# A change to a kernel

A Trainium2 kernel in Tile for eight cores. Each change is traced through the code before it is run; then its result is given, and at the end why.

## The inputs

From the reference program:

~~~python
D_MODEL = 1024
BATCH = 1
SEQ = 256
DEPTH = 2
D_MIX = D_MODEL
HG_HEADS = 4
HG_WIDTH = D_MIX // 4
HG_HEAD_DIM = HG_WIDTH // HG_HEADS
HG_KEY_DIM = 64
HG_CHUNK = 16
LRU_WIDTH = D_MIX // 4
LRU_BLOCKS = 4
LRU_BLOCK_DIM = LRU_WIDTH // LRU_BLOCKS
CONV_WIDTH = 4
LRU_C = 8.0
DA_WIDTH = D_MIX - HG_WIDTH - LRU_WIDTH
DA_HEADS = 4
DA_HEAD_DIM = DA_WIDTH // (2 * DA_HEADS)
Q_BLOCK = 128
D_FF = 3584
N_EXPERTS = 8
TOP_K = 2
N_DENSE = (DEPTH + 1) // 2
N_MOE = DEPTH // 2
DN_ALPHA = (2.0 * DEPTH) ** 0.25
DN_BETA = (8.0 * DEPTH) ** -0.25
EPS = 1e-5
PROJ_SIZES = (HG_HEADS * HG_KEY_DIM, HG_HEADS * HG_KEY_DIM, HG_WIDTH, HG_WIDTH,
              LRU_WIDTH, LRU_WIDTH, DA_WIDTH, DA_WIDTH, DA_WIDTH)
PROJ_SPLITS = tuple(sum(PROJ_SIZES[:i + 1]) for i in range(len(PROJ_SIZES) - 1))
D_PROJ = sum(PROJ_SIZES)
kernel_name = 'hybrid_hgrn2_rglru_diffattn_moe_deepnorm'
~~~

The reference program's inputs, by name, type and shape, before any split over the cores:

~~~text
x: bfloat16 [1, 256, 1024]
w_in: bfloat16 [2, 1024, 3072]
w_out: bfloat16 [2, 1024, 1024]
hg_lb_logits: bfloat16 [2, 256]
hg_norm_g: bfloat16 [2, 256]
lru_conv_w: bfloat16 [2, 4, 256]
lru_conv_b: bfloat16 [2, 256]
lru_wa: bfloat16 [2, 4, 64, 64]
lru_ba: bfloat16 [2, 256]
lru_wx: bfloat16 [2, 4, 64, 64]
lru_bx: bfloat16 [2, 256]
lru_lambda: bfloat16 [2, 256]
da_lq1: bfloat16 [2, 64]
da_lk1: bfloat16 [2, 64]
da_lq2: bfloat16 [2, 64]
da_lk2: bfloat16 [2, 64]
da_norm_g: bfloat16 [2, 512]
ln1_g: bfloat16 [2, 1024]
ln1_b: bfloat16 [2, 1024]
ln2_g: bfloat16 [2, 1024]
ln2_b: bfloat16 [2, 1024]
ffn_wg: bfloat16 [1, 1024, 3584]
ffn_wu: bfloat16 [1, 1024, 3584]
ffn_wd: bfloat16 [1, 3584, 1024]
router_w: bfloat16 [1, 1024, 8]
moe_wg: bfloat16 [1, 8, 1024, 3584]
moe_wu: bfloat16 [1, 8, 1024, 3584]
moe_wd: bfloat16 [1, 8, 3584, 1024]
~~~

## The kernel

This version passes the check below. Parts that the changes do not touch are left out, as marked.

~~~python
import math
import ml_dtypes
import numpy as np
import concourse.bass as bass
from concourse import mybir
from concourse.dve_ops import TENSOR_MUL_SAT
BF = mybir.dt.bfloat16
F32 = mybir.dt.float32
ACT = mybir.ActivationFunctionType
ALU = mybir.AluOpType
AX = mybir.AxisListType
GROUPS = [list(range(8))]
ALPHA = float((2.0 * 2) ** 0.25)
EPS = 1e-5
EMAX = 2.0 ** 60
H4 = ("core_b", "hbm")
ALL8 = ("core_a", "core_b", "hbm")
def input_shard_spec():
    return {
        "hg_lb_logits": (None, H4),
        "hg_norm_g": (None, H4),
        "lru_conv_w": (None, None, H4),
        "lru_conv_b": (None, H4),
        "lru_wa": (None, H4, None, None),
        "lru_ba": (None, H4),
        "lru_wx": (None, H4, None, None),
        "lru_bx": (None, H4),
        "lru_lambda": (None, H4),
        "da_norm_g": (None, H4),
# ... lines 30 to 38 stand in the diff
    mats, masks = [], []
    for L in (64, 32, 16, 8, 4, 2, 1):
        A = np.zeros((128, 128), np.float32)
        M = np.zeros((128, 128), np.float32)
        for t in range(128):
            blk = t // (2 * L) * 2 * L
            mid = blk + L
            if t >= mid:
                A[mid:t + 1, t] = 1.0
                M[blk:mid, t] = 1.0
            else:
                A[t + 1:mid, t] = 1.0
        mats.append(A)
        masks.append(M)
    pre_q = (u[:, None] <= u[None, :]).astype(np.float32)
    pre_k = (u[:, None] > u[None, :]).astype(np.float32)
    return mats, masks, pre_q, pre_k
def _const_tables():
    bf = ml_dtypes.bfloat16
    mats, masks, pre_q, pre_k = _level_tables()
    ident = np.eye(128, dtype=np.float32)
    upper = (np.arange(128)[:, None] < np.arange(128)[None, :]).astype(np.float32)
    iota = np.broadcast_to(np.arange(256, dtype=np.float32) - 256.0, (128, 256))
    q = np.arange(128)[:, None]
    k = np.arange(128)[None, :]
    causal = np.where(k <= q, 0.0, -1e30)
    keep = np.concatenate([ident, upper, iota, np.zeros((128, 128)), causal], axis=1)
    mix = np.concatenate(mats[:4] + [pre_k] + mats[4:] + [pre_q, masks[3], ident] + masks[4:], axis=1)
    return keep.astype(bf), mix.astype(bf)
def kernel(tc, ins, outs):
    nc = tc.nc
    out = outs[0]
    V, S, G, T = nc.vector, nc.scalar, nc.gpsimd, nc.tensor
# ... lines 72 to 75 left out
    pid = nc.partition_id()
    hh = pid % 4
    role = pid // 4
    rh = (pid // 4) * (pid % 4)
# ... lines 80 to 83 left out
    with st:
        cst = st.enter_context(tc.sbuf_pool(name="cst", bufs=1))
        moew = st.enter_context(tc.sbuf_pool(name="moew", bufs=1))
        wts = st.enter_context(tc.sbuf_pool(name="wts", bufs=1))
        act = st.enter_context(tc.sbuf_pool(name="act", bufs=1))
        st.enter_context(tc.manual_schedule(engines={ET.PE, ET.Activation, ET.DVE, ET.SP}))
        psum_box = [None]
        def ps(shape, dtype=F32, name="ps"):
            return psum_box[0].tile(shape, dtype, tag="ps", name=name)
        BLK = 14336
        OFF_FG, OFF_FU, OFF_FD, OFF_WO, OFF_WI, OFF_TBL = 0, 7168, 14336, 22528, 30720, 43008
        dmas = []
        gate = [None]
        def load(dst, src, lag=None):
            d = nc.sync.dma_start(out=dst, in_=src)
            if gate[0] is not None:
                tc.add_manual_dep(d.ins, gate[0].ins.name, SYNC, reason="exchange before bulk loads")
                gate[0] = None
            if lag and len(dmas) >= lag:
                tc.add_manual_dep(d.ins, dmas[-lag].ins.name, SYNC, reason="bounded queue")
            dmas.append(d)
            return d
        def w_in_tile(l):
            return wts.tile([128, 8, 704], BF, name=f"w_in{l}", offset=OFF_WI)
        def w_in_load(w, l, which, lag=None):
            src = ins["w_in"][l].rearrange("(k p) c -> p k c", p=128)
            plan = {
                "A": (64, 256 + 64 * hh + 1792 * role + 64 * rh, 128),
                "B": (192, 512 + 64 * hh + 1024 * role + 64 * rh, 128),
                "C": (384, 64 * hh + 2560 * role + 64 * rh, 128),
                "D": (576, 768 + 64 * hh + 256 * role, 64),
                "E": (640, 1280 + 64 * hh, 64),
            }
            for c in which:
                dst, off, n = plan[c]
                load(w[:, :, dst:dst + n], src[:, :, bass.ds(off, n)], lag)
        def w_in_dup(w, eng, dsts=(0, 512, 320)):
            for dst in dsts:
                eng.tensor_copy(w[:, :, dst:dst + 64], w[:, :, dst + 64:dst + 128])
        def w_out_load(l, lag=None):
            w = wts.tile([128, 2, 1024], BF, name=f"w_out{l}", offset=OFF_WO + 4096 * l)
            src = ins["w_out"][l]
            load(w[:, 0, :], src[bass.ds(64 * hh + 512 * role + 64 * rh, 128), :], lag)
            load(w[:, 1, :], src[bass.ds(64 * hh + 256, 128), :], lag)
            return w
        xin = moew.tile([128, 2, 1024], BF, name="xin", offset=7 * BLK)
        com = cst.tile([128, 768], BF, name="com")
        S.dma_start(out=com[:, 0:128], in_=keep_d[:, 0:128])
        load(xin[:, 0, :], ins["x"][0, 0:128, :])
        load(xin[:, 1, :], ins["x"][0, 128:256, :])
        mixt = wts.tile([128, 1792], BF, name="mixt", offset=OFF_TBL)
        w_in = [w_in_tile(0), None]
        w_in_load(w_in[0], 0, "ABD")
        load(com[:, 128:768], keep_d[:, 128:768])
        load(mixt[:, 0:1152], mix_d[:, 0:1152])
# ... lines 139 to 141 left out
        ident = com[:, 0:128]
        upper = com[:, 128:256]
        iota = com[:, 256:512]
# ... lines 145 to 153 left out
        onesf = cst.tile([128, 128], F32, name="onesf")
# ... lines 155 to 174 left out
        q.dma_start(out=rows[32:40, 0:64], in_=ins["lru_conv_w"][:, :, :].rearrange("l j c -> (l j) c"))
        q.dma_start(out=rows[40:42, 0:64], in_=ins["lru_conv_b"][:, :])
        q2.dma_start(out=rows[0:2, 0:64], in_=ins["lru_ba"][:, :])
        q2.dma_start(out=rows[0:2, 64:128], in_=ins["lru_bx"][:, :])
        q2.dma_start(out=rows[2:4, 0:64], in_=ins["lru_lambda"][:, :])
        q.dma_start(out=rows[42:44, 0:64], in_=ins["hg_lb_logits"][:, :])
        q.dma_start(out=gwt[0:64, :, 0:64], in_=ins["lru_wa"][:, 0].rearrange("l i j -> i l j"))
        q.dma_start(out=gwt[64:128, :, 64:128], in_=ins["lru_wx"][:, 0].rearrange("l i j -> i l j"))
        q2.dma_start(out=rows[4:6, :], in_=ins["da_norm_g"][:, :])
        q2.dma_start(out=rows[6:8, 0:64], in_=ins["hg_norm_g"][:, :])
        for i, n in enumerate(("da_lq1", "da_lk1", "da_lq2", "da_lk2")):
            q.dma_start(out=rows[8 + 2 * i:10 + 2 * i, 0:64], in_=ins[n][:, :])
        for i, n in enumerate(("ln1_g", "ln1_b", "ln2_g", "ln2_b")):
            q.dma_start(out=rowl[16 * i:16 * i + 16, :], in_=ins[n][:, :].rearrange("l (t c) -> (l t) c", c=128))
        q.dma_start(out=rw[:], in_=ins["router_w"][0].rearrange("(k p) e -> p k e", p=128))
        nc.gpsimd.dma_start(out=lbl[:], in_=ins["hg_lb_logits"][:, :].unsqueeze(0).broadcast_to([128, 2, 64]))
        ag = act.tile([128, 2, 8, 128], BF, name="ag")
        agh = [ag[:, i].rearrange("p s (k t) -> p s k t", k=4) for i in range(2)]
        def gathered(k):
            return agh[k // 4][:, :, k % 4, :]
        x2 = act.tile([128, 2, 8, 128], BF, name="x2")
        psum_cm = tc.psum_pool(name="psA", bufs=8)
        psum_box[0] = psum_cm.__enter__()
        def warm(n):
            pw_ = ps([128, 256], name="warm")
            for _ in range(n):
# ... lines 201 to 204 left out
        for h in range(2):
            for g in range(2):
                pt = ps([128, 4, 128], BF, name="xT")
                for j in range(4):
                    kt = g * 4 + j
                    T.transpose(pt[:, j, :], xin[:, h, kt * 128:(kt + 1) * 128], ident)
                if g == 0:
                    V.tensor_copy(x2[:, h, 0:4, :], pt[:])
                else:
                    S.copy(x2[:, h, 4:8, :], pt[:])
        def split():
            for i in range(2):
                for h in range(2):
                    dst = x2[:, h, 4 * i:4 * i + 4].rearrange("p k (s t) -> p k s t", s=4)
                    src = agh[i][:, 4 * h:4 * h + 4].rearrange("p s k t -> p k s t")
                    if i == 0 and h == 1:
                        S.copy(dst, src)
                    else:
                        V.tensor_copy(dst, src)
        xo = act.tile([128, 256], F32, name="xo")
        V.tensor_copy(xo[:].rearrange("p (a k t) -> p a k t", a=1, k=8), x2[:, bass.ds(role, 1), :, bass.ds(hh * 32, 32)])
# ... lines 226 to 233 left out
        def col(i, p0=0, p1=128):
            return cols[p0:p1, i:i + 1]
        def conv_diag(l):
            for j in range(4):
                V.tensor_scalar(wdiag[l][:, j, :], ident, col(32 + 4 * l + j), None, ALU.mult)
        def param_cols():
            V.tensor_copy(rows[32:44, 64:128], rows[32:44, 0:64])
            prow = ps([128, 128], BF, name="prow")
            T.transpose(prow[:], rows[:], ident)
            V.tensor_copy(cols[:], prow[:, 0:48])
        def params_rest():
            for l in range(2):
                li = 0.8 - 0.6 * math.exp(-0.3 * l)
                V.tensor_tensor(prm[:, 8 + l:9 + l], tl[:, 6 + l:7 + l], tl[:, 4 + l:5 + l], ALU.subtract)
                V.tensor_scalar(prm[:, 8 + l:9 + l], prm[:, 8 + l:9 + l], -li, None, ALU.add)
                V.tensor_scalar(prm[:, 10 + l:11 + l], cols[:, 4 + l:5 + l], 1.0 - li, None, ALU.mult)
        def late_params():
            V.tensor_tensor(tl[:, 2:3], cols[:, 43:44], cols[:, 42:43], ALU.subtract)
            V.tensor_tensor(lb[:], lbl[:, 0, :], lbl[:, 1, :], ALU.subtract)
            S.activation(tl[:, 2:3], tl[:, 2:3], ACT.Exp)
            S.activation(lb[:], lb[:], ACT.Exp)
            V.tensor_scalar(tl[:, 2:3], tl[:, 2:3], EMAX, None, ALU.min)
            conv_diag(1)
            S.activation(tl[:, 2:3], tl[:, 2:3], ACT.Ln, bias=1.0)
            V.tensor_scalar(lb[:], lb[:], 1.0, EMAX, ALU.add, ALU.min)
            V.reciprocal(lb[:], lb[:])
            prow = ps([128, 128], BF, name="prow")
            T.transpose(prow[:], rowl[:], ident)
            V.tensor_copy(lnc[:], prow[:, 0:64])
            V.tensor_scalar(prm[:, 6:7], tl[:, 2:3], -1.0, None, ALU.mult)
        LAG = 4
        fgu = wts.tile([128, 8, 2, 448], BF, name="fgu", offset=OFF_FG)
        fgh = moew.tile([128, 8, 2, 64], BF, name="fgh", offset=6 * BLK + 2048)
        fwd = wts.tile([128, 4, 1024], BF, name="fwd", offset=OFF_FD)
        def load_ffn():
            for i, n in enumerate(("ffn_wg", "ffn_wu")):
                src = ins[n][0].rearrange("(k p) f -> p k f", p=128)
                for k2 in range(4):
                    load(fgu[:, 2 * k2:2 * k2 + 2, i, :], src[:, 2 * k2:2 * k2 + 2, :], LAG)
                G.tensor_copy(fgh[:, :, i, :], fgu[:, :, i, 0:64])
            src = ins["ffn_wd"][0]
            G.memset(fwd[0:64, 3, :], 0.0)
# ... lines 276 to 301 stand in the diff
            for _ in range(n):
                next(chunks)
        def exchange(pieces, **how):
            n = len(pieces)
            with tc.collective(replica_groups=GROUPS, shared_outs=[d for d, _ in pieces], sems=n + 1) as cc:
                mine = cc.sems[n]
                incs = []
                for i, (dst, src) in enumerate(pieces):
                    incs.append(cc.remote_dma_broadcast_einops(dst, src, remote_sem=cc.sems[i], local_sem=mine, **how))
                    gate[0] = cc.last_trigger
                cc.wait_inc(mine, n * nc.gpsimd.remote_dma_broadcast_local_sem_inc,
                            acquire_for_writing=[s_ for _, s_ in pieces], block_collective=True)
                for i, (dst, _) in enumerate(pieces):
                    cc.wait_inc(cc.sems[i], incs[i], acquire=[dst])
        def a2a(dst, src):
            exchange([(dst[:, q], src[:, q]) for q in range(4)], rearrange="R p S c -> S p R c")
        def allgather(dst, srcs):
            exchange([(dst[:, i], srcs[i][:]) for i in range(2)], repeat="R p c -> S p R c")
        def new_psum(name, bufs=8):
            nonlocal psum_cm
            psum_cm.__exit__(None, None, None)
            psum_cm = tc.psum_pool(name=name, bufs=bufs)
            psum_box[0] = psum_cm.__enter__()
        def pack(send, quarter, src, eng):
            dst = send[:, quarter].rearrange("p s (k t) -> p k s t", k=2)
            s_ = src.rearrange("p k (s t) -> p k s t", s=8)
            if eng == 0:
                V.tensor_copy(dst, s_)
            else:
                S.copy(dst, s_)
        def mixer(l, pool, send):
            W = w_in[l]
            f_ = [pool.tile([128, 256], F32, name=f"f{i}") for i in range(7)]
            b_ = [pool.tile([128, n], BF, name=f"b{i}") for i, n in enumerate((1024, 1024, 1024, 256, 264, 256, 256, 128, 512))]
            OT = pool.tile([128, 256], BF, name="OT")
            mx = pool.tile([128, 8], F32, name="mx")
            M = act.tile([128, 8, 256], BF, tag="recv", name="scr")[:].rearrange("p a b -> p (a b)")
            if l == 0:
                def mv(k):
                    return x2[:, :, k, :]
# ... lines 342 to 348 left out
            def proj(name, c0, n):
                p_ = ps([n, 256], name=name)
                for k in range(8):
                    T.matmul(ov(p_[:]), W[:, k, c0:c0 + n], mv(k), start=(k == 0), stop=(k == 7))
                return p_
            def tokens(name, cols_of):
                p_ = ps([128, 2, 128], name=name)
                for h in range(2):
                    for k in range(8):
                        rhs = cols_of(k)
                        o_ = p_[:, h, :] if len(rhs.shape) == 2 else p_[:, h, :].rearrange("p (a c) -> p a c", a=2)
                        T.matmul(o_, x2[:, h, k, :], rhs, start=(k == 0), stop=(k == 7))
                return p_
            def project_out(parts):
                for g in range(4):
                    p_ = ps([128, 2, 256], name="pwo")
                    for j in range(2):
                        d = (2 * g + j) * 128
                        for n, (w, o) in enumerate(parts):
                            T.matmul(p_[:, j, :], w[:, d:d + 128], o, start=(n == 0), stop=(n == len(parts) - 1))
                    pack(send, g, p_[:], g % 2)
            with tc.If(pid < 4) as arm:
                ek, e1, eq, eg, gt, rs = (f_[i] for i in range(6))
                E, QE, KE = ([b_[i][:, 512 * b:512 * b + 512].rearrange("p (s t) -> p s t", s=4) for b in range(2)] for i in range(3))
                kk, nv, qq, sq = b_[3], b_[4], b_[5], b_[6]
                nl = nv[:, 0:128].rearrange("p (h c) -> p h c", h=2)
                vi = nv[:, 128:256].rearrange("p (h c) -> p h c", h=2)
# ... lines 376 to 381 left out
                S.activation(e1v[:, 0], ptm[:, :, 0:64], ACT.Exp, scale=-1.0)
# ... lines 383 to 386 left out
                else:
                    V.tensor_tensor(e1v[:, 1], e1v[:, 0], lb[:].unsqueeze(1).broadcast_to([128, 2, 64]), ALU.mult)
                    S.activation(e1[:], e1[:], ACT.Ln, bias=1.0)
                    V.tensor_tensor(nl, e1v[:, 0], e1v[:, 1], ALU.subtract)
# ... lines 391 to 398 left out
                for b in range(2):
                    p_ = ps([128, 512], name="pD")
                    T.matmul(p_[0:64, :], nl[:, b, :], a_low, start=True, stop=True)
# ... lines 402 to 432 left out
                for b in range(2):
                    s_ = ps([128, 4, 128], name="slv")
# ... lines 435 to 476 left out
            with arm.Else():
# ... lines 478 to 536 left out
                plg = proj("plg", 640, 64)
# ... lines 538 to 594 left out
        def reduce_ln(send, n, l, res_, waits, loads=None, last=False):
            recv = act.tile([128, 4, 8, 64], BF, tag="recv", name="recv")
# ... lines 597 to 606 left out
            y = act.tile([128, 256], F32, tag="y", bufs=2, name="y")
            y3 = y[:].rearrange("p (k t) -> p k t", k=8)
            pst = ps([128, 64], name="pst")
# ... lines 610 to 612 left out
            for q, p_ in enumerate(quarters):
                for r in range(8):
                    T.matmul(p_[:], ident, recv[:, q, r, :], start=False, stop=(r == 7))
                pq = p_[:].rearrange("p (k t) -> p k t", k=2)
                V.tensor_copy(yb[:, 2 * q:2 * q + 2, 0, :], pq)
                V.tensor_tensor(yb[:, 2 * q:2 * q + 2, 1, :], yb[:, 2 * q:2 * q + 2, 0, :], yb[:, 2 * q:2 * q + 2, 0, :], ALU.mult)
                S.copy(y3[:, 2 * q:2 * q + 2, :], pq)
# ... lines 620 to 624 left out
            warm(20 if last else 36)
            m2 = act.tile([128, 32], F32, tag="m2", bufs=2, name="m2")
            mean = act.tile([128, 32], F32, tag="mean", bufs=2, name="mean")
            bc = mean[:].unsqueeze(1).broadcast_to([128, 4, 32])
            V.tensor_copy(mean[:], pst[:, 0:32])
            V.tensor_tensor(m2[:], mean[:], mean[:], ALU.mult)
            V.tensor_tensor(y3[:, 0:4, :], y3[:, 0:4, :], bc, ALU.subtract)
            V.tensor_tensor(m2[:], pst[:, 32:64], m2[:], ALU.subtract)
            V.tensor_tensor(y3[:, 4:8, :], y3[:, 4:8, :], bc, ALU.subtract)
            V.tensor_scalar(m2[:], m2[:], 0.0, None, ALU.max)
            S.activation(m2[:], m2[:], ACT.Ln, bias=epsc[:])
            prs = ps([128, 32], name="prs")
            S.activation(prs[:], m2[:], ACT.Exp, scale=-0.5)
            gi = 32 * (n - 1) + 8 * l
            bi = gi + 16
            gb = lnc[:, gi:gi + 8].unsqueeze(2).broadcast_to([128, 8, 32])
            bb = lnc[:, bi:bi + 8].unsqueeze(2).broadcast_to([128, 8, 32])
            V.tensor_tensor(y3, y3, gb, ALU.mult)
            xn = [act.tile([128, 128], BF, tag=f"xn{i}", name=f"xn{i}") for i in range(2)]
            halves = [slice(0, 4), slice(4, 8)]
            for k in halves:
                V.tensor_tensor(y3[:, k, :], y3[:, k, :], prs[:].unsqueeze(1).broadcast_to([128, 4, 32]), ALU.mult)
            for i, k in enumerate(halves):
                V.tensor_tensor(xn[i][:].rearrange("p (k t) -> p k t", k=4), y3[:, k, :], bb[:, k, :], ALU.add)
            if not last:
                V.tensor_tensor(y3, y3, bb, ALU.add)
            return xn, None if last else residual(y)
        def ffn(pool, send):
            def tile7(out_, w):
                for k in range(8):
                    T.matmul(out_.rearrange("p (s t) -> p s t", s=8), w(k), gathered(k), start=(k == 0), stop=(k == 7))
            h_ = [pool.tile([128, 256], BF, name=f"fh{c}") for c in range(4)]
            e = [pool.tile([128, 256], F32, name=f"fe{c}") for c in range(4)]
            V.memset(h_[3][0:64, :], 0.0)
            gu = ps([128, 256], name="gu")
            tile7(gu[:], lambda k: fgh[:, k].rearrange("p a c -> p (a c)"))
            S.activation(e[3][64:128, :], gu[0:64, :], ACT.Silu)
            V.tensor_tensor(h_[3][64:128, :], gu[64:128, :], e[3][64:128, :], ALU.mult)
            for c in range(3):
                gu = ps([128, 2, 256], name="gu")
                for i in range(2):
                    tile7(gu[:, i, :], lambda k: fgu[:, k, i, 64 + 128 * c:192 + 128 * c])
                S.activation(e[c][:], gu[:, 0, :], ACT.Silu)
                V.tensor_tensor(h_[c][:], gu[:, 1, :], e[c][:], ALU.mult)
            S.preload_act_table_set("natural_log_exp_and_others")
            for g in range(4):
                pdn = ps([128, 2, 256], name="pdn")
                for j in range(2):
                    d = (2 * g + j) * 128
                    for n, c in enumerate((3, 0, 1, 2)):
                        T.matmul(pdn[:, j, :], fwd[:, c, d:d + 128], h_[c][:], start=(n == 0), stop=(n == 3))
                pack(send, g, pdn[:], g % 2)
        def new_send():
            return act.tile([128, 4, 8, 64], BF, tag="send", name="send")
        xo = residual(xo)
        load_ffn()
        pump(6)
        send = new_send()
        with tc.sbuf_pool(name="mx0", bufs=1) as pool:
            mixer(0, pool, send)
        w_in[1] = w_in_tile(1)
        def first_window():
            pump(6)
            late_params()
        xn, xo = reduce_ln(send, 1, 0, xo, (12, 0), first_window)
        S.preload_act_table_set("silu_and_others")
        allgather(ag[:], xn)
        w_in_load(w_in[1], 1, "ABCDE", LAG)
        w_out.append(w_out_load(1, LAG))
        pump(9)
        send = new_send()
        with tc.sbuf_pool(name="ffn", bufs=1) as pool:
            ffn(pool, send)
        xn, xo = reduce_ln(send, 2, 0, xo, (1, 7), lambda: pump(6))
        allgather(ag[:], xn)
        S.preload_act_table_set("exp_and_others")
        w_in_dup(w_in[1], V)
        split()
        pump(20)
        send = new_send()
        with tc.sbuf_pool(name="mx1", bufs=1) as pool:
# ... lines 706 to 712 stand in the diff
            plg = ps([128, 2, 8], name="plg")
            for h in range(2):
                for k in range(8):
                    T.matmul(plg[:, h, :], x2[:, h, k, :], rw[:, k, :], start=(k == 0), stop=(k == 7))
            warm(3)
            xt = act.tile([128, 2, 1024], BF, tag="recv", name="xt")
# ... lines 719 to 730 stand in the diff
                ptx.append(ps([128, 1024], BF, name="ptx"))
# ... lines 732 to 779 stand in the diff
                for h in range(2):
                    V.tensor_scalar(Ps[e][:, h, :], iota, pos[:, h, e:e + 1], None, ALU.is_equal)
            onehot(0)
# ... lines 783 to 804 stand in the diff
                for g in range(4):
                    pgx = ps([128, 2, 256], name="pgx")
                    for j in range(2):
                        k = 2 * g + j
                        for h in range(2):
                            T.matmul(shp(pgx[:, j, :], rT["n", e]), xt[:, h, 128 * k:128 * k + 128], shp(P[:, h, :], rT["n", e]),
                                     start=(h == 0), stop=(h == 1))
                    dst = xg[:, 2 * g:2 * g + 2, :]
                    if g % 2:
# ... lines 814 to 905 stand in the diff
        res = moew.tile([32, 2, 8, 512], BF, name="res", offset=2 * BLK)
        fin = []
        for i in range(2):
            fin.append(moew.tile([32, 512], BF, name=f"fin{i}", offset=BLK + 1024 * i))
            pfin = ps([32, 512], BF, name="pfin")
            for k in range(4):
                T.transpose(pfin[:, 128 * k:128 * k + 128], xn[i][:, 32 * k:32 * k + 32], ident)
            if i:
                S.copy(fin[i][:], pfin[:])
            else:
                V.tensor_copy(fin[i][:], pfin[:])
        allgather(res[:], fin)
        rows_out = out[0].rearrange("(r p) (i c) -> i p r c", p=32, i=2)
        for i in range(2):
            nc.sync.dma_start(out=rows_out[i], in_=res[:, i])
        psum_cm.__exit__(None, None, None)
~~~

## The check

Each version is built for the chip and then run in the instruction-level simulator with its race detector on. The run must end, and the outputs must be finite and agree with the reference within bounds. A version can fail by a data race, a semaphore race, a deadlock, NaN or inf, wrong values, a read of memory that it has not written, or a refusal by the build. The simulator fills memory that was never written with NaN and refuses most reads of bytes that still belong to an earlier tile. Tile gives a tile its slot at its first write; tiles of one tag take their slots in the order in which the code first writes them, while other ready work may be reordered; a deadlock over slots is found when the kernel is built.

## Change 1, to the kernel above

~~~diff
--- before.py
+++ after.py
@@ -30,9 +30,9 @@
         "ffn_wg": (None, None, ALL8),
         "ffn_wu": (None, None, ALL8),
         "ffn_wd": (None, ALL8, None),
-        "moe_wg": (None, ("core_a", "core_b"), None, "hbm"),
-        "moe_wu": (None, ("core_a", "core_b"), None, "hbm"),
-        "moe_wd": (None, ("core_a", "core_b"), "hbm", None),
+        "moe_wg": (None, "core_a", None, H4),
+        "moe_wu": (None, "core_a", None, H4),
+        "moe_wd": (None, "core_a", H4, None),
     }
 def _level_tables():
     u = np.arange(128)
@@ -276,26 +276,20 @@
             load(fwd[64:128, 3, :], src[0:64, :], LAG)
             for c in range(3):
                 load(fwd[:, c, :], src[64 + 128 * c:192 + 128 * c, :], LAG)
-        place = {("g", 0): 0, ("u", 0): 1, ("d", 0): 2, ("g", 1): 3, ("u", 1): 4, ("d", 1): 0}
         mw = {}
-        def block_tile(kind, e):
-            b = place[kind, e]
-            pool, off = (moew, 2 * BLK * b) if b < 4 else (wts, 0)
-            if kind == "d":
-                t_ = pool.tile([128, 14, 1024], BF, name=f"m{kind}{e}", offset=off)
-                src = ins["moe_wd"][0, e].rearrange("(c p) d -> p c d", p=128)
-                cuts = [(c, slice(0, 1024)) for c in range(14)]
-            else:
-                t_ = pool.tile([128, 8, 1792], BF, name=f"m{kind}{e}", offset=off)
-                src = ins["moe_wg" if kind == "g" else "moe_wu"][0, e].rearrange("(k p) f -> p k f", p=128)
-                cuts = [(k, slice(896 * i, 896 * i + 896)) for k in range(8) for i in range(2)]
-            mw[kind, e] = t_
-            return t_, src, cuts
         def moe_chunks():
-            for kind, e in (("g", 0), ("u", 0), ("d", 0), ("g", 1), ("u", 1), ("d", 1)):
-                t_, src, cuts = block_tile(kind, e)
-                for k, f in cuts:
-                    load(t_[:, k, f], src[:, k, f], LAG)
+            blocks = [(kind, e) for e in range(4) for kind in "gud"]
+            for i, (kind, e) in enumerate(blocks):
+                pool, b = (moew, i) if i < 8 else (wts, i - 8) if i < 10 else (moew, i - 10)
+                if kind == "d":
+                    t_ = pool.tile([128, 7, 1024], BF, name=f"m{kind}{e}", offset=BLK * b)
+                    src = ins["moe_wd"][0, e].rearrange("(c p) d -> p c d", p=128)
+                else:
+                    t_ = pool.tile([128, 8, 896], BF, name=f"m{kind}{e}", offset=BLK * b)
+                    src = ins["moe_wg" if kind == "g" else "moe_wu"][0, e].rearrange("(k p) f -> p k f", p=128)
+                mw[kind, e] = t_
+                for k in range(7 if kind == "d" else 8):
+                    load(t_[:, k, :], src[:, k, :], LAG)
                     yield kind, e
         chunks = moe_chunks()
         def pump(n):
@@ -706,7 +700,7 @@
             mixer(1, pool, send)
         xn, xo = reduce_ln(send, 1, 1, xo, (10, 0), lambda: pump(7))
         allgather(ag[:], xn)
-        pump(78 - 54)
+        pump(77 - 54)
         split()
         new_psum("psM", 4)
         with tc.sbuf_pool(name="moe", bufs=1) as pool, tc.psum_pool(name="psAcc", bufs=1) as psacc:
@@ -719,12 +713,12 @@
             m8 = pool.tile([128, 2, 8], F32, name="m8")
             for h in range(2):
                 V.max(m8[:, h, :], plg[:, h, :])
-            mine = plg[:, :, bass.ds((pid // 2) * 2, 2)]
-            selb = pool.tile([128, 2, 2], BF, name="selb")
-            V.tensor_tensor(selb[:], mine, m8[:, :, 1:2].broadcast_to([128, 2, 2]), ALU.is_ge)
-            lo = pool.tile([128, 2, 3], F32, name="lo")
-            V.tensor_tensor(lo[:, :, 0:2], mine, m8[:, :, 0:1].broadcast_to([128, 2, 2]), ALU.subtract)
-            V.tensor_tensor(lo[:, :, 2:3], m8[:, :, 1:2], m8[:, :, 0:1], ALU.subtract)
+            mine = plg[:, :, bass.ds(role * 4, 4)]
+            selb = pool.tile([128, 2, 4], BF, name="selb")
+            V.tensor_tensor(selb[:], mine, m8[:, :, 1:2].broadcast_to([128, 2, 4]), ALU.is_ge)
+            lo = pool.tile([128, 2, 5], F32, name="lo")
+            V.tensor_tensor(lo[:, :, 0:4], mine, m8[:, :, 0:1].broadcast_to([128, 2, 4]), ALU.subtract)
+            V.tensor_tensor(lo[:, :, 4:5], m8[:, :, 1:2], m8[:, :, 0:1], ALU.subtract)
             S.activation(lo[:], lo[:], ACT.Exp)
             ptx = []
             for h in range(2):
@@ -732,48 +726,66 @@
                 for k in range(8):
                     T.transpose(ptx[h][:, 128 * k:128 * k + 128], x2[:, h, k, :], ident)
                 if h == 0:
-                    ppos = ps([128, 3, 2], name="ppos")
+                    ppos = ps([128, 3, 4], name="ppos")
                     T.matmul(ppos[:, 2, :], onesb[:], selb[:, 0, :], start=True, stop=False)
                     T.matmul(ppos[:, 2, :], onesb[:], selb[:, 1, :], start=False, stop=True)
                     T.matmul(ppos[:, 0, :], upper, selb[:, 0, :], start=True, stop=True)
                     T.matmul(ppos[:, 1, :], onesb[:], selb[:, 0, :], start=True, stop=False)
                     T.matmul(ppos[:, 1, :], upper, selb[:, 1, :], start=False, stop=True)
             warm(5)
-            cnt = pool.tile([128, 2], mybir.dt.int32, name="cnt")
-            V.tensor_scalar(cnt[:], ppos[:, 2, :], 1.0, None, ALU.max)
-            pos = pool.tile([128, 2, 2], F32, name="pos")
+            cnt = pool.tile([128, 7], mybir.dt.int32, name="cnt")
+            V.tensor_scalar(cnt[:, 0:4], ppos[:, 2, :], 1.0, None, ALU.max)
+            pos = pool.tile([128, 2, 4], F32, name="pos")
             V.scalar_tensor_tensor(pos[:], selb[:], -256.0, ppos[:, 0:2, :], ALU.mult, ALU.add)
             S.copy(xt[:, 0, :], ptx[0][:])
             S.preload_act_table_set("silu_and_others")
-            rT, rS, rV = {}, {}, {}
-            counts = {}
-            def load_count(eng, e):
-                counts[e] = eng.value_load(cnt[0:1, e:e + 1], min_val=1, max_val=256)
-            def set_shapes(eng, out_, e, pats, which):
-                for i in which:
-                    key, pat = pats[i]
-                    s_ = eng.shape_register(len(pats) * e + i)
-                    eng.move_shape([s_], [[f(counts[e]) for f in pat]])
-                    out_[key, e] = s_
-            def one(r_):
-                return (1, r_)
-            def full(n):
-                return lambda r_: (1, (r_ - 1) // 128 * (n - 1) + 1)
-            pair, pad = [lambda r_: (256, 2), one], [lambda r_: (264, 2), one]
-            pats_T = (("n", [one]), ("n2", [full(256)]), ("nt", [full(128)]))
-            pats_S = (("pair", pair), ("pad", pad))
-            pats_V = (("pair", pair), ("pad", pad), ("nt", [lambda r_: (128, 4), full(128)]))
+            rT, rS, rV, offs = {}, {}, {}, {}
+            def value(eng, i, lo_, hi):
+                return eng.value_load(cnt[0:1, i:i + 1], min_val=lo_, max_val=hi)
+            def set_shape(eng, out_, key, pat):
+                s_ = eng.shape_register(len(out_))
+                eng.move_shape([s_], [pat])
+                out_[key] = s_
             def count(e):
-                for eng, out_, pats in ((S, rS, pats_S), (V, rV, pats_V)):
-                    load_count(eng, e)
-                    set_shapes(eng, out_, e, pats, range(len(pats)))
-            def count_pe(e, step):
-                if step == 0:
-                    load_count(T, e)
-                else:
-                    set_shapes(T, rT, e, pats_T, [step - 1])
-            def shp(ap, r):
-                return ap.shape_from_register(r)
+                for eng, out_ in ((S, rS), (V, rV)):
+                    n = value(eng, e, 1, 256)
+                    set_shape(eng, out_, ("one", e), [(1, n)])
+                    set_shape(eng, out_, ("pair", e), [(256, 2), (1, n)])
+            def offset(e):
+                for eng, key in ((S, "S"), (V, "V")):
+                    offs[key, e] = value(eng, 3 + e, 0, 512)
+            def pe_registers():
+                for e in range(4):
+                    n = value(T, e, 1, 256)
+                    yield
+                    set_shape(T, rT, ("n", e), [(1, n)])
+                    yield
+                    if e == 3:
+                        for w in (128, 256):
+                            set_shape(T, rT, (w, "B", 1), [(1, (n - 1) // 128 * (w - 1) + 1)])
+                            yield
+                n = value(T, 6, 1, 512)
+                yield
+                for tile in (1, 2, 3):
+                    for w in (128, 256):
+                        set_shape(T, rT, (w, "A", tile), [(1, reach(n, tile) * (w - 1) + 1)])
+                        yield
+            def reach(n, tile):
+                q_ = (n - 1) // 128
+                return q_ // tile if tile > 1 else (q_ + 2) // 3
+            def late_registers():
+                n = value(V, 3, 1, 256)
+                set_shape(V, rV, ("nt", "B", 1), [(128, 4), (1, (n - 1) // 128 * 127 + 1)])
+                for eng, out_ in ((S, rS), (V, rV)):
+                    n = value(eng, 6, 1, 512)
+                    for tile in ((1,) if eng is S else (1, 2, 3)):
+                        set_shape(eng, out_, ("nt", "A", tile), [(128, 4), (1, reach(n, tile) * 127 + 1)])
+            def shp(ap, r_):
+                return ap.shape_from_register(r_)
+            steps = pe_registers()
+            def step(n=1):
+                for _ in range(n):
+                    next(steps, None)
             Ps = {}
             def onehot(e):
                 Ps[e] = pool.tile([128, 2, 256], BF, tag="P", bufs=2, name="P")
@@ -783,22 +795,59 @@
             V.tensor_copy(xt[:, 1, :], ptx[1][:])
             acc = [psacc.tile([128, 2, 256], F32, name=f"acc{g}") for g in range(4)]
             count(0)
-            for step in range(4):
-                count_pe(0, step)
+            step(2)
             cw = pool.tile([128, 2, 1], F32, name="cw")
-            cwb = pool.tile([128, 2, 2, 2], BF, name="cwb")
-            def combine():
-                V.tensor_scalar(cw[:], lo[:, :, 2:3], 1.0, None, ALU.add)
+            csum = pool.tile([128, 4], F32, name="csum")
+            nv = pool.tile([128, 2, 8], F32, name="nv")
+            nm = pool.tile([128, 2, 8], F32, name="nm")
+            vv = pool.tile([128, 2, 2, 2], F32, name="vv")
+            eq = pool.tile([128, 2, 3], F32, name="eq")
+            wab = pool.tile([128, 2, 2], F32, name="wab")
+            PW = pool.tile([128, 2, 768], BF, name="PW")
+            PT = pool.tile([128, 6, 256], BF, name="PT")
+            tmp = pool.tile([128, 256], BF, name="tmp")
+            def dense():
+                V.tensor_copy(csum[:], ppos[:, 2, :])
+                V.tensor_tensor_scan(csum[:], onesf[:, 0:4], csum[:], 0.0, ALU.mult, ALU.add)
+                V.tensor_scalar(cnt[:, 4:6], csum[:, 0:2], 512.0, None, ALU.min)
+                V.tensor_scalar(cnt[:, 6:7], csum[:, 2:3], 1.0, 512.0, ALU.max, ALU.min)
+                V.memset(nv[:], -4096.0)
+                V.scalar_tensor_tensor(nv[:, :, 0:3], selb[:, :, 0:3], 1024.0, ppos[:, 0:2, 0:3], ALU.mult, ALU.subtract)
+                V.tensor_tensor(nv[:, :, 1:3], nv[:, :, 1:3], csum[:, 0:2].unsqueeze(1).broadcast_to([128, 2, 2]), ALU.subtract)
+                V.tensor_scalar(cw[:], lo[:, :, 4:5], 1.0, None, ALU.add)
                 V.reciprocal(cw[:], cw[:])
-                V.tensor_tensor(lo[:, :, 0:2], lo[:, :, 0:2], cw[:].broadcast_to([128, 2, 2]), ALU.mult)
-                V.tensor_copy(cwb[:, :, :, 0], lo[:, :, 0:2])
-                V.tensor_tensor(cwb[:, :, :, 1], lo[:, :, 0:2], cwb[:, :, :, 0], ALU.subtract)
-            cws = pool.tile([128, 2, 2], F32, name="cws")
-            PT = pool.tile([128, 2, 2, 256], BF, name="PT")
-            yT = x2[:].rearrange("p a k t -> p (a k t)").rearrange("p (d s) -> p d s", d=8)
-            ysl = ag[:].rearrange("p i a b -> p (i a b)").rearrange("p (s d) -> p s d", s=2)
-            xgs = [act.tile([128, 8, 256], BF, tag="send", name="xgA"), wts.tile([128, 8, 256], BF, name="xgB", offset=OFF_TBL)]
-            hm = [wts.tile([128, 14, 256], BF, name=f"hm{i}", offset=2 * BLK + 7168 * i) for i in range(2)]
+                V.tensor_tensor(lo[:, :, 0:4], lo[:, :, 0:4], cw[:].broadcast_to([128, 2, 4]), ALU.mult)
+                for h in range(2):
+                    V.max(nm[:, h, :], nv[:, h, :])
+                for i in range(2):
+                    V.tensor_scalar(vv[:, i], nm[:, :, 0:2], -1.0, 768.0 - 256.0 * i, ALU.mult, ALU.add)
+                for i in range(2):
+                    V.tensor_tensor(eq[:], nv[:, :, 0:3], nm[:, :, i:i + 1].broadcast_to([128, 2, 3]), ALU.is_equal)
+                    V.tensor_tensor(eq[:], eq[:], lo[:, :, 0:3], ALU.mult)
+                    V.reduce_sum(wab[:, :, i], eq[:], axis=AX.X)
+            def weighted(i, h):
+                dst = PW[:, h, 256 * i:256 * i + 256]
+                if i == 2:
+                    V.tensor_scalar(dst, iota, pos[:, h, 3:4], lo[:, h, 3:4], ALU.is_equal, ALU.mult)
+                else:
+                    V.tensor_scalar(dst, iota, vv[:, i, h, 0:1], wab[:, h, 0:1], ALU.is_equal, ALU.mult)
+                    V.tensor_scalar(tmp[:], iota, vv[:, i, h, 1:2], wab[:, h, 1:2], ALU.is_equal, ALU.mult)
+                    V.tensor_tensor(dst, dst, tmp[:], ALU.add)
+            def slot_major(i):
+                ppt = ps([128, 2, 256], BF, name="ppt")
+                for s_ in range(2):
+                    for h in range(2):
+                        d = 256 * i + 128 * s_
+                        T.transpose(ppt[:, s_, 128 * h:128 * h + 128], PW[:, h, d:d + 128], ident)
+                V.tensor_copy(PT[:, 2 * i:2 * i + 2, :], ppt[:])
+            yA = wts.tile([128, 8, 768], BF, name="yA", offset=OFF_WI)
+            hm = wts.tile([128, 7, 256], BF, name="hm", offset=OFF_TBL)
+            xgs = [act.tile([128, 8, 256], BF, tag="send", name="xgA"), wts.tile([128, 8, 256], BF, name="xgB", offset=OFF_TBL + 3584)]
+            ysl = {}
+            for i, t_ in enumerate((ag[:].rearrange("p i a b -> p (i a b)"), x2[:].rearrange("p a k t -> p (a k t)"),
+                                    xgs[1][:].rearrange("p a b -> p (a b)"))):
+                for j in range(2):
+                    ysl["AAB"[i], (2 * i + j) % 4] = t_[:, 1024 * j:1024 * j + 1024]
             def gather(e):
                 P = Ps[e]
                 xg = xgs[e % 2]
@@ -814,92 +863,118 @@
                         V.tensor_copy(shp(dst, rV["pair", e]), shp(pgx[:], rV["pair", e]))
                     else:
                         S.activation(shp(dst, rS["pair", e]), shp(pgx[:], rS["pair", e]), ACT.Copy)
-            def slot_major(e):
-                P = Ps[e]
-                ppt = ps([128, 2, 256], BF, name="ppt")
-                pcw = ps([128, 2, 2], name="pcw")
-                for s_ in range(2):
-                    for h in range(2):
-                        T.transpose(ppt[:, s_, 128 * h:128 * h + 128], P[:, h, 128 * s_:128 * s_ + 128], ident)
-                for s_ in range(2):
-                    for h in range(2):
-                        T.matmul(pcw[:, s_, :], P[:, h, 128 * s_:128 * s_ + 128], cwb[:, h, e, :], start=(h == 0), stop=(h == 1))
-                V.tensor_copy(PT[:, e], ppt[:])
-                V.reduce_sum(cws[:, e, :], pcw[:], axis=AX.X)
-            def up_gate(e):
-                wg_, wu_, xg, h_ = mw["g", e], mw["u", e], xgs[e % 2], hm[e % 2]
-                for c in range(7):
-                    pg_ = ps([128, 2, 256], name="mpg")
-                    pu_ = ps([128, 2, 256], name="mpu")
-                    for (p_, w_) in ((pg_, wg_), (pu_, wu_)):
-                        for j in range(2):
-                            f = 2 * c + j
-                            for k in range(8):
-                                T.matmul(shp(p_[:, j, :], rT["n", e]), w_[:, k, 128 * f:128 * f + 128], shp(xg[:, k, :], rT["n", e]),
-                                         start=(k == 0), stop=(k == 7))
-                    sl = pool.tile([128, 2, 264], F32, tag="sl", bufs=2, name="sl")
-                    s_ap, h_ap = sl[:, :, 0:256], h_[:, 2 * c:2 * c + 2, :]
-                    S.activation(shp(s_ap, rS["pad", e]), shp(pg_[:], rS["pair", e]), ACT.Silu)
-                    V.custom_op(TENSOR_MUL_SAT, out=shp(h_ap, rV["pair", e]), in0=shp(pu_[:], rV["pair", e]), in1=shp(s_ap, rV["pad", e]), s0=3e38, s1=-3e38)
-                    if e == 0 and c < 4:
-                        count_pe(1, c)
-                    if e == 0 and c == 4:
-                        count(1)
+            def up_gate(e, extra):
+                xg = xgs[e % 2]
+                for f in range(7):
+                    p_ = ps([128, 2, 256], name="mgu")
+                    for j, kind in enumerate("gu"):
+                        for k in range(8):
+                            T.matmul(shp(p_[:, j, :], rT["n", e]), mw[kind, e][:, k, 128 * f:128 * f + 128], shp(xg[:, k, :], rT["n", e]),
+                                     start=(k == 0), stop=(k == 7))
+                    sl = pool.tile([128, 256], F32, tag="sl", bufs=2, name="sl")
+                    S.activation(shp(sl[:], rS["one", e]), shp(p_[:, 0, :], rS["one", e]), ACT.Silu)
+                    V.custom_op(TENSOR_MUL_SAT, out=shp(hm[:, f, :], rV["one", e]), in0=shp(p_[:, 1, :], rV["one", e]),
+                                in1=shp(sl[:], rV["one", e]), s0=3e38, s1=-3e38)
+                    step()
+                    if extra.get(f):
+                        extra[f]()
             def down(e):
-                w_, h_ = mw["d", e], hm[e % 2]
+                yB = None
                 for g in range(4):
                     p_ = ps([128, 2, 256], name="pdn")
                     for j in range(2):
                         d = 128 * (2 * g + j)
-                        for f in range(14):
-                            T.matmul(shp(p_[:, j, :], rT["n", e]), w_[:, f, d:d + 128], shp(h_[:, f, :], rT["n", e]), start=(f == 0), stop=(f == 13))
-                    dst = yT[:, 2 * g:2 * g + 2, :]
+                        for f in range(7):
+                            T.matmul(shp(p_[:, j, :], rT["n", e]), mw["d", e][:, f, d:d + 128], shp(hm[:, f, :], rT["n", e]), start=(f == 0), stop=(f == 6))
+                    k = slice(2 * g, 2 * g + 2)
+                    if e == 3:
+                        if g == 0:
+                            yB = act.tile([128, 8, 256], BF, tag="recv", name="yB")
+                        if g % 2:
+                            V.tensor_copy(shp(yB[:, k, :], rV["pair", e]), shp(p_[:], rV["pair", e]))
+                        else:
+                            S.activation(shp(yB[:, k, :], rS["pair", e]), shp(p_[:], rS["pair", e]), ACT.Copy)
+                        continue
+                    key = "SV"[g % 2]
+                    o = bass.ds(offs[key, e], 256) if e else slice(0, 256)
                     if g % 2:
-                        V.tensor_copy(shp(dst, rV["pair", e]), shp(p_[:], rV["pair", e]))
+                        V.tensor_copy(yA[:, k, o], p_[:])
                     else:
-                        S.activation(shp(dst, rS["pair", e]), shp(p_[:], rS["pair", e]), ACT.Copy)
-            def slots(e):
+                        S.copy(yA[:, k, o], p_[:])
+                return yB
+            def slots(src, part, tile):
+                dst = ysl[part, tile]
+                c = slice(128 * tile, 128 * tile + 128)
                 for g in range(2):
-                    p0 = ps([128, 512], BF, name="ptr")
+                    o = dst[:, 512 * g:512 * g + 512]
+                    if tile == 0:
+                        p0 = ps([128, 512], BF, name="ptr")
+                        for d in range(4):
+                            T.transpose(p0[:, 128 * d:128 * d + 128], src[:, 4 * g + d, c], ident)
+                        if g:
+                            S.copy(o, p0[:])
+                        else:
+                            V.tensor_copy(o, p0[:])
+                        continue
+                    p1 = ps([128, 4, 128], name="ptr1")
+                    n = rT[128, part, tile]
                     for d in range(4):
-                        T.transpose(p0[:, 128 * d:128 * d + 128], yT[:, 4 * g + d, 0:128], ident)
-                    if g:
-                        S.activation(ysl[:, 0, 512:1024], p0[:], ACT.Copy, scale=cws[:, e, 0:1])
+                        T.matmul(shp(p1[:, d, :], n), src[:, 4 * g + d, c], shp(ident, n), start=True, stop=True)
+                    o4 = o.rearrange("p (j t) -> p j t", j=4)
+                    if g and ("nt", part, tile) in rS:
+                        n = rS["nt", part, tile]
+                        S.activation(shp(o4, n), shp(p1[:], n), ACT.Copy)
                     else:
-                        V.tensor_scalar(ysl[:, 0, 0:512], p0[:], cws[:, e, 0:1], None, ALU.mult)
-                for g in range(2):
-                    p1 = ps([128, 4, 128], name="ptr1")
-                    for j in range(4):
-                        T.matmul(shp(p1[:, j, :], rT["nt", e]), yT[:, 4 * g + j, 128:256], shp(ident, rT["nt", e]), start=True, stop=True)
-                    dst = ysl[:, 1, 512 * g:512 * g + 512].rearrange("p (j t) -> p j t", j=4)
-                    V.tensor_scalar(shp(dst, rV["nt", e]), shp(p1[:], rV["nt", e]), cws[:, e, 1:2], None, ALU.mult)
-            def scatter(e):
-                for g in range(4):
-                    for j in range(2):
-                        d = 128 * (2 * g + j)
-                        T.matmul(acc[g][:, j, :], ysl[:, 0, d:d + 128], PT[:, e, 0, :], start=False, stop=False)
-                        T.matmul(shp(acc[g][:, j, :], rT["n2", e]), ysl[:, 1, d:d + 128], shp(PT[:, e, 1, :], rT["n2", e]),
-                                 start=False, stop=(e == 1 and j == 1))
+                        n = rV["nt", part, tile]
+                        V.tensor_copy(shp(o4, n), shp(p1[:], n))
+            def scatter(part, tile, g, last=False):
+                i = tile + (4 if part == "B" else 0)
+                for j in range(2):
+                    d = 128 * (2 * g + j)
+                    w = ysl[part, tile][:, d:d + 128]
+                    if tile == 0:
+                        T.matmul(acc[g][:, j, :], w, PT[:, i, :], start=False, stop=False)
+                    else:
+                        n = rT[256, part, tile]
+                        T.matmul(shp(acc[g][:, j, :], n), w, shp(PT[:, i, :], n), start=False, stop=last and j == 1)
             gather(0)
             for g in range(4):
                 T.matmul(acc[g][:].rearrange("p a t -> p (a t)"), zerob[:], com[:, 0:512], start=True, stop=False)
+            dense()
             onehot(1)
-            combine()
-            up_gate(0)
-            pump(14)
+            up_gate(0, {0: lambda: count(1)})
+            offset(1)
+            pump(15)
             gather(1)
+            onehot(2)
+            down(0)
+            count(2)
+            up_gate(1, {1: lambda: offset(2), 2: lambda: weighted(0, 0), 4: lambda: weighted(0, 1), 5: lambda: weighted(2, 0), 6: lambda: weighted(2, 1)})
+            gather(2)
+            onehot(3)
             slot_major(0)
+            slot_major(2)
+            down(1)
+            up_gate(2, {0: lambda: count(3), 2: lambda: weighted(1, 0), 4: lambda: weighted(1, 1), 5: late_registers})
+            gather(3)
             slot_major(1)
-            down(0)
-            up_gate(1)
+            down(2)
+            up_gate(3, {})
             S.preload_act_table_set("natural_log_exp_and_others")
-            slots(0)
-            down(1)
-            scatter(0)
-            slots(1)
-            scatter(1)
+            for tile in range(4):
+                slots(yA, "A", tile)
+            yB = down(3)
+            for g in range(4):
+                scatter("A", 0, g)
+            slots(yB, "B", 0)
+            slots(yB, "B", 1)
+            for g in range(4):
+                for tile in (1, 2, 3):
+                    scatter("A", tile, g)
             send = new_send()
             for g in range(4):
+                scatter("B", 0, g)
+                scatter("B", 1, g, last=True)
                 pack(send, g, acc[g][:], g % 2)
         new_psum("psZ", 8)
         xn, _ = reduce_ln(send, 2, 1, xo, (1, 7), last=True)
~~~

### Trace

1. Hunks in order.
- Shard spec: `moe_wg/wu/wd` become four experts per core and a quarter of F (896).
- Weight stream: 12 blocks of `BLK` bytes replace 6 double blocks. Pumps are 77-54 and 15.
- Router head: `selb`, `lo`, `ppos` and `cnt` widen to 4, 5, 4 and 7 columns.
- Registers: `count`, `offset`, `pe_registers` and `late_registers` replace the old set-up.
- Combine: `dense`, `weighted` and `slot_major` build `PW` and `PT` for six slot tiles. New buffers are `yA` (wts, `OFF_WI`), one `hm` (`OFF_TBL`), `xgB` (+3584) and `yB` (tag `recv`).
- `up_gate`, `down`, `slots` and `scatter` are rewritten, and the driver is reordered.

2. Sharding. `role = pid // 4` and `hh = pid % 4`, with `ALL8` naming core_a first, so core_a matches `role`. `mine = plg[:, :, bass.ds(role * 4, 4)]` selects those four experts. The F slice of 896 gives 7 tiles of 128, as `range(7)` uses. Consistent.

3. Chunk counts. An expert has 8+8+7 = 23 chunks, four have 92. Blocks 0 to 9 hold 23+23+23+8 = 77. The printed pumps before the changed one are 6, 6, 9, 6, 20 and 7, which is 54; then 23 gives 77 and 15 gives 92. The last 15 are `u3` and `d3` in moew blocks 0 and 1, over `g0` and `u0`. `pump(15)` follows `up_gate(0)`, their last reader.

4. Do earlier tiles in those places end in time? `g2` is chunks 46 to 53 at `6 * BLK`, over `fgh`. The pump of 20 brings the total to 47, after `ffn`. Blocks 8 and 9 cover wts 0 to 28672, over the FFN weights and `w_out1` (26624 to 30720), and are pumped only after mixer 1. `xin` at `7 * BLK` is last read at the start. The stream closes.

5. Space in wts. `yA` is 8*768*2 = 12288 bytes, 30720 to 43008, exactly to `OFF_TBL`. `hm` is 3584 bytes, to 46592; `xgB` then takes 4096, to 50688. No overlap among them. The old `xgB` and `mixt` occupied from 43008, and mixer 1 is finished by then. PSUM is four `psM` banks plus four `acc` banks, so eight.

6. Register sequence on PE. `step(2)` loads and sets expert 0. Each `up_gate` takes seven more steps. Expert 1 needs steps 3 and 4, done in `up_gate(0)`; expert 3 needs step 8, also there. The generator has 8+2+1+6 = 17 steps: 2+7+7 = 16 after `up_gate(1)`, and the rest in `up_gate(2)`. `rT[256, "A", 3]` exists before `scatter`. `cnt[:, 6]` is written in `dense`, before step 11 in `up_gate(1)`. V and S entries are set before use too: `offset(1)` precedes `down(1)`, `offset(2)` precedes `down(2)`, `late_registers` precedes `slots`.

7. Slot arithmetic. `nv = 1024*sel - pos - off`, so `vv = 768 - 256i - nm` equals slot - 256 - 256i, to compare with `iota` = j - 256. Correct. A token choosing two of experts 0 to 2 has two entries, covered by `vv[..., 0]` and `[..., 1]`. A nonselected column is at most 0, so its `vv` is at least 256 and meets no iota value. `reach` gives 1 for tile 1 when q is 1 to 3, tile 2 when 2 or 3, tile 3 when 3. Sound.

8. Operands. `dense` reads one PSUM tensor per instruction (`ppos`), the other inputs from SBUF. `tensor_tensor_scan` runs over `csum` with `onesf[:, 0:4]`. No PSUM operand reaches GpSimd. The Trainium skill allows at most one PSUM tensor input on VectorE; kept.

9. Coverage in `down`. The matmuls write `shp(p_[:, j, :], rT["n", e])`, n columns of each 256. For e < 3 the evacuation is `V.tensor_copy(yA[:, k, o], p_[:])` or `S.copy(yA[:, k, o], p_[:])`, unshaped: all 256 columns. Eight experts share 512 choices, so n averages 64. With n = 64, columns 64 to 255 of `p_` were not written for this tile; the bank last held an `mgu` or `pgx` tile, itself shaped, or something older. Does a line fill the rest? No memset of `p_` is printed, and both removed evacuations carried `shp` on source and destination. So this copy takes in bytes belonging to an earlier PSUM tile, at `down(0)`.

10. Coverage of `yA`. Suppose that PSUM read were tolerated. Windows written are 0:256, n0:n0+256 and n0+n1 to n0+n1+256. With counts near 64 the last ends near 384. `slots(yA, "A", 3)` uses `src[:, 4*g + d, c]` with c = 384:512 as the stationary operand. Only the moving `ident` and output are shaped (at least one column), so all 128 stationary columns are read even when tile 3 is empty. Those need n0+n1 >= 256 to have been written. Underneath lies `w_in1`, 30720 to 41984; for k = 7 column 384 begins at 30720+10752+768 = 42240, past `w_in1`, where no printed tile writes.

11. `yB` has the same form: it is written with `rS["pair", e]` and `rV["pair", e]`, n columns, while `slots(yB, "B", 0)` transposes all 128 columns and tile 1 loads 128:256 as stationary. It is a new `recv` tile with no fill. The removed `yT` was a view of `x2`, and old `ysl` a view of `ag`, both whole tiles already written, so leftover columns there were the tile's own finite data.

12. `ysl["B", 1]` is the upper half of `xgB`. `gather` fills only n columns per k, and `slots` writes one column per 128 when n3 <= 128. `scatter("B", 1, ...)` then loads full 128-column weights. Another unfilled read. By contrast `ysl["A", *]` in `ag` and `x2` is fully written.

13. Ranking. Step 9 comes first and occurs for any expert with fewer than 256 tokens; steps 10 to 12 follow it independently. Reads of uninitialised or foreign bytes should be refused before a NaN or bad value reaches an output. A checker that credits a shaped write with its whole static extent would spare these. The forecast is a failure by reading memory this version never wrote, expected at the unshaped evacuation in `down(0)`.

Verdict before the run: it reads memory that it has not written, or goes out of bounds (chance of passing: 14 in 100).

### Result

The version read memory that it had not written, or went out of bounds.

~~~text
concourse.bass_interp.WorkerFailure: Worker process crashed during simulation: 1 (exit code 1), 2 (exit code 1), 3 (exit code 1), 4 (exit code 1), 5 (exit code 1), 6 (exit code 1), 7 (exit code 1), 8 (exit code 1)
Worker 1 raised RuntimeError: Attempt to read data for psum tensor pdn_2264 (id: 150) accessed memory that's potentially conflicting with
- pwo_1401 (line 92, id: 96)
- pgx_2237 (line 92, id: 146)
~~~

## Trying a fix

Step 9 found this: `pdn_2264` (id 150) is `p_` in `down`, and its unshaped evacuation reads bytes still belonging to `pwo_1401` (id 96) and `pgx_2237` (id 146). Steps 10 to 12 name the same slip in `yA`, `yB` and `ysl["B", 1]`; all are mended.

~~~diff
--- before.py
+++ after.py
@@ -844,4 +844,7 @@
             hm = wts.tile([128, 7, 256], BF, name="hm", offset=OFF_TBL)
             xgs = [act.tile([128, 8, 256], BF, tag="send", name="xgA"), wts.tile([128, 8, 256], BF, name="xgB", offset=OFF_TBL + 3584)]
+            V.memset(hm[:, 0, :], 0.0)
+            V.memset(xgs[1][:, 4:8, :], 0.0)
+            V.memset(yA[:, :, 256:512], 0.0)
             ysl = {}
             for i, t_ in enumerate((ag[:].rearrange("p i a b -> p (i a b)"), x2[:].rearrange("p a k t -> p (a k t)"),
@@ -886,5 +889,8 @@
                         d = 128 * (2 * g + j)
                         for f in range(7):
-                            T.matmul(shp(p_[:, j, :], rT["n", e]), mw["d", e][:, f, d:d + 128], shp(hm[:, f, :], rT["n", e]), start=(f == 0), stop=(f == 6))
+                            o_, h_ = p_[:, j, :], hm[:, f, :]
+                            if f:
+                                o_, h_ = shp(o_, rT["n", e]), shp(h_, rT["n", e])
+                            T.matmul(o_, mw["d", e][:, f, d:d + 128], h_, start=(f == 0), stop=(f == 6))
                     k = slice(2 * g, 2 * g + 2)
                     if e == 3:
@@ -892,7 +898,7 @@
                             yB = act.tile([128, 8, 256], BF, tag="recv", name="yB")
                         if g % 2:
-                            V.tensor_copy(shp(yB[:, k, :], rV["pair", e]), shp(p_[:], rV["pair", e]))
+                            V.tensor_copy(yB[:, k, :], p_[:])
                         else:
-                            S.activation(shp(yB[:, k, :], rS["pair", e]), shp(p_[:], rS["pair", e]), ACT.Copy)
+                            S.copy(yB[:, k, :], p_[:])
                         continue
                     key = "SV"[g % 2]
~~~

The first matmul of each group writes all 256 columns from an initialised `hm[:, 0, :]`, so every evacuation reads its own tile. The memsets cover `yA` columns 256 to 511 and the half of `xgB` behind `ysl["B", 1]`; `yB` is filled by whole copies. Spare columns stay finite and meet zero weights. No space is added. What may still show is a hidden fault, such as the bf16 rounding of the weights in `PW`, or an ordering fault later on. Chance of passing: 77 in 100.

The patched version passed the check.

The run confirms that the unshaped read of `p_` was the fault and that the patch cures it: the first matmul of each group writes all 256 columns. The memsets and the whole copies into `yB` were not tested alone; the patched version was not run on a chip. Given up are the shaped first matmul of each group and the shaped evacuation of local expert 3. The printed lines show no other place to mend.

## Why change 1 failed

The rule, as the check's text and the message show it, is that most reads may not take in bytes that still belong to an earlier tile, an evacuation such as this one among them. A write through a shape register claims only the columns it covers, so such a reader has to stay within columns that the tile has written, or the rest of what it reads has to be written first.

Before the change both evacuations in `down` went through `rV["pair", e]` or `rS["pair", e]`, the same count as the matmuls. Their target `yT` was a view of the fully written `x2`, so its unshaped readers met finite data.

By the code a chip would probably survive the old read. The older tiles hold earlier matmul results, later windows overwrite the tails of local experts 0 and 1, and unused slots meet zero entries of `PW` and so of `PT`. Not run.

The trace in hindsight. The forecast was right, and step 9 decided it.

Step 13 is false in "occurs for any expert with fewer than 256 tokens": only local experts 0 to 2, since `e == 3` evacuates through `rV["pair", e]` and `rS["pair", e]`. Its remark on a checker that credits a shaped write with its whole static extent does not hold for step 10: the copies into `yA` are unshaped already, and the columns past the last window would still be unwritten.

The message does not reach steps 10 to 12. The patched version mends all three places together with step 9, so its pass does not show which of them the check would have refused. Step 10's "no printed tile writes" holds for the printed lines; whether a left-out line writes there is not shown.

To carry over. When matmuls write a PSUM tile through a shape register, check that the evacuation reads no column beyond those written, or that some write fills the rest first. When an intermediate moves from a fully written buffer to a fresh tile, check that its full-width reads find every column written.
